# A change to a kernel

A Trainium2 kernel in Tile for eight cores. Each change is traced through the code before it is run; then its result is given, and at the end why.

## The inputs

From the reference program:

~~~python
D_MODEL = 1024
BATCH = 1
SEQ = 512
DEPTH = 1
D_RNN = D_MODEL
RNN_BLOCKS = 8
RNN_BLOCK_W = D_RNN // RNN_BLOCKS
CONV_RNN = 4
RG_LRU_C = 8.0
DIFF_HEADS = 4
DIFF_HEAD_DIM = 64
DIFF_QK = DIFF_HEADS * 2 * DIFF_HEAD_DIM
DIFF_WIDTH = DIFF_HEADS * 2 * DIFF_HEAD_DIM
FOX_HEADS = 8
FOX_HEAD_DIM = 64
FOX_WIDTH = FOX_HEADS * FOX_HEAD_DIM
N_BUCKETS = 32
MAX_EXACT = N_BUCKETS // 2
MAX_DISTANCE = 128
Q_BLOCK = 128
D_FF = ((8 * D_MODEL // 3 + 127) // 128) * 128
CONV_FFN = 3
N_BRANCH = 3
EPS = 1e-6
IN_WIDTHS = (D_RNN, D_RNN, DIFF_QK, DIFF_QK, DIFF_WIDTH, FOX_WIDTH, FOX_WIDTH, FOX_WIDTH, FOX_HEADS, N_BRANCH * D_MODEL)
N_IN = int(sum(IN_WIDTHS))
IN_SPLITS = tuple(int(v) for v in np.cumsum(IN_WIDTHS)[:-1])
kernel_name = "hybrid_rglru_diffattn_fox_gated_trunk"
~~~

The reference program's inputs, by name, type and shape, before any split over the cores:

~~~text
x: bfloat16 [1, 512, 1024]
norm1_g: bfloat16 [1, 1024]
w_in: bfloat16 [1, 1024, 8200]
rnn_conv_w: bfloat16 [1, 4, 1024]
rnn_conv_b: bfloat16 [1, 1024]
rg_w_r: bfloat16 [1, 8, 128, 128]
rg_b_r: bfloat16 [1, 1024]
rg_w_i: bfloat16 [1, 8, 128, 128]
rg_b_i: bfloat16 [1, 1024]
rg_a: bfloat16 [1, 1024]
diff_lq1: bfloat16 [1, 64]
diff_lk1: bfloat16 [1, 64]
diff_lq2: bfloat16 [1, 64]
diff_lk2: bfloat16 [1, 64]
diff_subln_g: bfloat16 [1, 128]
rel_bias: bfloat16 [32, 4]
fox_b_f: bfloat16 [1, 8]
gate_b: bfloat16 [1, 3, 1024]
w_br_rnn: bfloat16 [1, 1024, 1024]
w_br_diff: bfloat16 [1, 512, 1024]
w_br_fox: bfloat16 [1, 512, 1024]
w_out: bfloat16 [1, 1024, 1024]
norm2_g: bfloat16 [1, 1024]
ffn_up: bfloat16 [1, 1024, 5632]
ffn_conv_w: bfloat16 [1, 3, 5632]
ffn_conv_b: bfloat16 [1, 5632]
ffn_down: bfloat16 [1, 2816, 1024]
final_g: bfloat16 [1024]
~~~

## The kernel

This version passes the check below. Parts that the changes do not touch are left out, as marked.

~~~python
import math
import numpy as np
import ml_dtypes
import concourse.bass as bass
import concourse.tile as tile
from concourse import mybir
BF = mybir.dt.bfloat16
F32 = mybir.dt.float32
HF = mybir.dt.float16
A = mybir.AluOpType
AF = mybir.ActivationFunctionType
AX = mybir.AxisListType
C8 = ("core_a", "core_b", "hbm")
NEG = -1.0e30
LNEXP = "natural_log_exp_and_others"
TANHEXP = "exp_and_others"
def input_shard_spec():
    return {
        "rnn_conv_w": (None, None, C8),
        "rnn_conv_b": (None, C8),
        "rg_w_r": (None, C8, None, None),
        "rg_b_r": (None, C8),
# ... lines 23 to 27 left out
        "gate_b": (None, None, C8),
        "norm2_g": (None, C8),
        "final_g": (C8,),
        "w_br_rnn": (None, None, C8),
        "w_br_diff": (None, None, C8),
# ... lines 33 to 36 left out
def _bucket(n):
    if n < 16:
        return n
    v = 16 + int(np.float32(np.log(np.float32(n) / np.float32(16.0))) / np.float32(math.log(8.0)) * np.float32(16.0))
    return min(v, 31)
def _consts():
    i = np.arange(128)
# ... lines 44 to 56 left out
def kernel(tc, ins, outs):
    nc = tc.nc
    out = outs[0]
    ins = {k: v[tuple(slice(None) for _ in v.shape)] for k, v in ins.items()}
    pack, oh = _consts()
    pack_d = nc.inline_tensor(pack, name="cpack")
    oh_d = nc.inline_tensor(oh, name="coh")
    u_d = nc.dram_tensor("u_scratch", [1, 768], BF)
    NH = 2
    W = 512 // NH
    TH = 4 // NH
    LAM0 = 0.8 - 0.6 * math.exp(0.0)
    ROWS = [(0, 128), (128, 128), (256, 96)]
    with tc.sbuf_pool(name="const", bufs=1) as cp, tc.sbuf_pool(name="wts", bufs=1) as wp, \
# ... lines 71 to 73 left out
        x_t = [ap_.tile([128, 1024], BF, name=f"x_t{t}", tag=f"row{t}") for t in range(4)]
        xs = ins["x"][0].rearrange("(t p) c -> p t c", p=128)
        cpk = cp.tile([128, 4, 128], BF, name="cpk")
        mhalf = cp.tile([128, 8], F32, name="mhalf")
        nc.vector.memset(mhalf[:], -0.5)
        for t in (0, 1):
            nc.sync.dma_start(out=x_t[t][:], in_=xs[:, t, :])
        nc.scalar.dma_start(out=cpk[:, 0, :], in_=pack_d[:, 0:128])
        nc.scalar.preload_act_table_set(LNEXP)
        pid = nc.partition_id()
        w_in = ins["w_in"][0]
        def wslice(dst, src, off, n):
            nc.sync.dma_start(out=dst, in_=src[:, bass.ds(off, n)].rearrange("(k p) c -> p k c", p=128))
        w_v = wp.tile([128, 8, 193], BF, name="w_v")
        w_xr = wp.tile([128, 8, 128], BF, name="w_xr", tag="w_xr")
        wslice(w_v[:, :, 192:193], w_in, pid + 5120, 1)
        wslice(w_v[:, :, 0:128], w_in, (pid // 2) * 128 + 3072, 128)
        wslice(w_v[:, :, 128:192], w_in, pid * 64 + 4608, 64)
        for t in (3, 2):
            nc.sync.dma_start(out=x_t[t][:], in_=xs[:, t, :])
        wslice(w_xr[:], w_in, pid * 128, 128)
        bf_c = cp.tile([128, 1], BF, name="bf_c")
        nc.sync.dma_start(out=bf_c[:], in_=ins["fox_b_f"].to_broadcast([128, 1]))
        relc = cp.tile([33, 1], BF, name="relc")
        nc.vector.memset(relc[32:33, :], NEG)
        nc.sync.dma_start(out=relc[0:32, :], in_=ins["rel_bias"])
        oh_sb = cp.tile([33, 768], BF, name="oh_sb")
        nc.sync.dma_start(out=oh_sb[:], in_=oh_d[:, :])
        NP = 12
        prow = cp.tile([NP, 128], BF, name="prow")
        g1row = cp.tile([8, 128], BF, name="g1row")
        nc.gpsimd.dma_start(out=g1row[:], in_=ins["norm1_g"][0].rearrange("(a b) -> a b", b=128))
        nc.gpsimd.dma_start(out=prow[0:1, :], in_=ins["rg_a"])
        nc.gpsimd.dma_start(out=prow[1:5, :], in_=ins["rnn_conv_w"][0])
        nc.gpsimd.dma_start(out=prow[5:6, :], in_=ins["rnn_conv_b"])
        nc.gpsimd.dma_start(out=prow[6:7, :], in_=ins["rg_b_r"])
        nc.gpsimd.dma_start(out=prow[7:8, :], in_=ins["rg_b_i"])
        nc.gpsimd.dma_start(out=prow[8:11, :], in_=ins["gate_b"][0])
        nc.gpsimd.dma_start(out=prow[11:12, :], in_=ins["diff_subln_g"])
        BUFS = {"mm": 2, "s": 2, "t": 2, "o": 2}
        def psum(tag, shape=(128, 512), dt=F32):
            return pp.tile(list(shape), dt, name=tag, tag=tag, bufs=BUFS[tag])
        def mm_ps(shape=(128, 512)):
            return psum("mm", shape)
        yr_all = [rp.tile([128, 8, 256], HF, name=f"yr_all{c}") for c in range(2)]
        yd_all = [rp.tile([128, 8, 128], HF, name=f"yd_all{c}") for c in range(2)]
        yf_all = [rp.tile([64, 8, 256], HF, name=f"yf_all{c}") for c in range(2)]
        m_all = [rp.tile([128, 8, W], BF, name=f"m_all{c}") for c in range(NH)]
        x1_all = [rp.tile([128, 8, W], BF, name=f"x1_all{c}") for c in range(NH)]
        ss_all = [rp.tile([128, 8, TH], F32, name=f"ss_all{c}") for c in range(NH)]
        h_all = [[rp.tile([ROWS[j][1], 8, W], BF, name=f"h_all{c}_{j}") for j in range(3)] for c in range(NH)]
        x2_all = [rp.tile([128, 8, 128], BF, name=f"x2_all{t}") for t in range(4)]
        ss3_all = [rp.tile([128, 8, 1], F32, name=f"ss3_all{t}") for t in range(4)]
        shared = [*yr_all, *yd_all, *yf_all, *m_all, *x1_all, *ss_all, *[t for l in h_all for t in l], *x2_all, *ss3_all]
        with tc.collective(replica_groups=[list(range(8))], shared_outs=[t[:] for t in shared], sems=NH * 9 + 8) as cc:
            sem_i = [0]
            def ag(dst, src, pat="R p f -> S p R f"):
                k = sem_i[0]
                sem_i[0] += 1
                inc = cc.remote_dma_broadcast_einops(dst, src, remote_sem=cc.sems[k], repeat=pat)
                cc.wait_inc(cc.sems[k], inc, acquire=[dst])
            ident, anti, maskn, tri = (cpk[:, i, :] for i in range(4))
            def wtile(name, n=128, tag=None):
                return wp.tile([128, 8, n], BF, name=name, tag=tag or name)
            ident16 = cp.tile([128, 128], HF, name="ident16")
            onesb = cp.tile([128, 128], BF, name="onesb")
            nc.vector.memset(onesb[:], 1.0)
            wz = ap_.tile([128, 512], BF, name="wz", tag="kT")
            nc.vector.memset(wz[:], 0.0)
            ccol = ap_.tile([128, 4, 128], HF, name="ccol")
            nc.vector.memset(ccol[:], 0.0)
            qz = [ap_.tile([128, 256], HF, name=f"qz{c}") for c in range(2)]
            for c in range(2):
                nc.vector.memset(qz[c][:], 0.0)
            xp = ap_.tile([128, 515], HF, name="xp")
            nc.vector.memset(xp[:, 0:3], 0.0)
            qaug = ap_.tile([128, 512], HF, name="qaug")
            kaug = ap_.tile([128, 512], HF, name="kaug")
            nc.vector.memset(qaug[:], 0.0)
            for i in range(3):
                wps = psum("o", (128, 512))
                nc.tensor.matmul(wps[:], lhsT=onesb[:], rhs=wz[:], start=True, stop=True)
            ss = ap_.tile([128, 4], F32, name="ss")
            rstd = ap_.tile([128, 4], F32, name="rstd")
            diag = ap_.tile([128, 4, 128], HF, name="diag")
            hT = [ap_.tile([128, 2, 512], HF, name=f"hT{i}", tag=f"hT{i}") for i in range(4)]
            rb = ap_.tile([128, 512], HF, name="rb")
            ssb = ap_.tile([128, 4], F32, name="ssb")
            junk = [ap_.tile([128, 1024], BF, name="junk", tag=f"a{k}") for k in ("v", "2")]
            def stat(t):
                nc.scalar.activation(junk[0][:, 0:512], x_t[t][:, 0:512], AF.Square, scale=1.0 / 32, accum_out=ss[:, t:t + 1])
                nc.vector.scalar_tensor_tensor(junk[1][:, 0:512], x_t[t][:, 512:1024], 1.0 / 1024, x_t[t][:, 512:1024], A.mult, A.mult, accum_out=ssb[:, t:t + 1])
            def rstd1(h):
                h2 = slice(2 * h, 2 * h + 2)
                nc.vector.scalar_tensor_tensor(ss[:, h2], ss[:, h2], 1e-6, ssb[:, h2], A.add, A.add)
                nc.gpsimd.tensor_tensor(rstd[:, h2], ss[:, h2], mhalf[:, 0:2], A.pow)
            def mkdiag(t):
                nc.vector.tensor_scalar(diag[:, t, :], ident, rstd[:, t:t + 1], None, A.mult)
            def raw_t(t, tag, cut=4):
                pss = [psum(tag, (128, n, 128), BF) for n in (cut, 8 - cut)]
                for kd in range(8):
                    dst = pss[0][:, kd, :] if kd < cut else pss[1][:, kd - cut, :]
                    nc.tensor.transpose(dst, x_t[t][:, kd * 128:(kd + 1) * 128], ident)
                return pss
            def raw_evac(t, pss, cut=4):
                ts = slice(t * 128, (t + 1) * 128)
                for k0 in range(0, cut, 2):
                    n = min(2, cut - k0)
                    nc.vector.tensor_tensor(hT[k0 // 2][:, 0:n, ts], pss[0][:, k0:k0 + n, :],
                                            g1[:, k0:k0 + n].unsqueeze(2).to_broadcast([128, n, 128]), A.mult)
                for kd in range(cut, 8):
                    nc.scalar.activation(hT[kd // 2][:, kd % 2, ts], pss[1][:, kd - cut, :], AF.Copy, scale=g1[:, kd:kd + 1])
            g1 = cp.tile([128, 8], F32, name="g1")
            stat(0)
            h0 = raw_t(0, "mm")
            gps = psum("t", (128, 8), BF)
            nc.tensor.transpose(gps[:], g1row[:], ident[0:8, 0:8])
            nc.vector.tensor_copy(g1[:], gps[:])
# ... lines 192 to 196 left out
            for i in range(4):
                wps = psum("o", (128, 512))
                nc.tensor.matmul(wps[:], lhsT=onesb[:], rhs=wz[:], start=True, stop=True)
            def ls_a(e, zz):
                nc.vector.scalar_tensor_tensor(e, zz, -1.0, zz, A.mult, A.min)
                nc.scalar.activation(e, e, AF.Exp)
            def ls_b(e):
                nc.scalar.activation(e, e, AF.Ln, bias=1.0)
            def ls_c(dst, e, zz):
                nc.vector.scalar_tensor_tensor(dst, zz, 0.0, e, A.min, A.subtract)
            nc.vector.tensor_copy(ident16[:], ident)
            ident16 = ident16[:]
            mkdiag(0)
            mkdiag(1)
            w_dk, w_dq, w_fqk, w_gr = wtile("w_dk"), wtile("w_dq"), wtile("w_fqk"), wtile("w_gr")
            w_g = wp.tile([128, 8, 3, 128], BF, name="w_g")
            wslice(w_dk[:], w_in, (pid // 2) * 128 + 2560, 128)
            wr = wp.tile([128, 2, 128], BF, name="wr")
            nc.sync.dma_start(out=wr[:, 0, :], in_=ins["rg_w_r"][0, 0])
            nc.sync.dma_start(out=wr[:, 1, :], in_=ins["rg_w_i"][0, 0])
            wslice(w_dq[:], w_in, (pid // 2) * 128 + 2048, 128)
            nc.sync.dma_start(out=cpk[:, 1:4, :], in_=pack_d[:, 128:512].rearrange("p (a b) -> p a b", a=3))
            wslice(w_gr[:], w_in, pid * 128 + 1024, 128)
            wslice(w_fqk[:, :, 0:64], w_in, pid * 64 + 3584, 64)
            wslice(w_fqk[:, :, 64:128], w_in, pid * 64 + 4096, 64)
            z = ap_.tile([128, 4], F32, name="z")
            lqk = cp.tile([128, 4, 64], BF, name="lqk")
            for i, n in enumerate(("diff_lq1", "diff_lk1", "diff_lq2", "diff_lk2")):
                nc.gpsimd.dma_start(out=lqk[:, i, :], in_=ins[n].to_broadcast([128, 64]))
            nc.gpsimd.memset(qaug[64:65, :], -1.0)
            nc.gpsimd.memset(qaug[96:97, :], -1.0)
            ups = [ap_.tile([128, 2, 514], HF, name=f"up{j}") for j in range(3)]
            for u in ups:
                nc.gpsimd.memset(u[:, :, 0:2], 0.0)
            def proj(w, ps, ks=range(8), rhs=None):
                for kd in ks:
                    nc.tensor.matmul(ps, lhsT=w[:, kd, :], rhs=(hn(kd) if rhs is None else rhs(kd)), start=(kd == 0), stop=(kd == 7))
            hN = [ap_.tile([128, 2, 512], HF, name=f"hN{i}", tag=f"row{i}") for i in range(4)]
            def norm_h(i):
                nc.vector.tensor_tensor(hN[i][:], hT[i][:], rb[:].unsqueeze(1).to_broadcast([128, 2, 512]), A.mult)
            def hn(kd, sl=slice(None)):
                return hN[kd // 2][:, kd % 2, sl]
            vv = ap_.tile([128, 4, 192], HF, name="vv")
            def vproj(t, tag):
                ps = psum(tag, (128, 193))
                for kd in range(8):
                    nc.tensor.matmul(ps[:], lhsT=hT[kd // 2][:, kd % 2, t * 128:(t + 1) * 128], rhs=w_v[:, kd, :], start=(kd == 0), stop=(kd == 7))
                return ps
            def v_evac(t, ps):
                nc.scalar.activation(vv[:, t, :], ps[:, 0:192], AF.Copy, scale=rstd[:, t:t + 1])
            def z_evac(t, ps):
                nc.vector.scalar_tensor_tensor(z[:, t:t + 1], ps[:, 192:193], rstd[:, t:t + 1], bf_c[:, 0:1], A.mult, A.add)
            fpc = cp.tile([128, 6, 4], F32, name="fpc")
            fdiag = ap_.tile([128, 3, 3, 128], HF, name="fdiag")
            pc2 = cp.tile([128, 2], F32, name="pc2")
            g2c, fgc = pc2[:, 0:1], pc2[:, 1:2]
            gd = cp.tile([128, 128], BF, name="gd")
            def prep_ffn():
                p2s = psum("s", (128, 2), BF)
                nc.tensor.transpose(p2s[:], prow2[:], ident[0:2, 0:2])
                nc.vector.tensor_copy(pc2[:], p2s[:])
                fps = psum("s", (128, 6, 4), BF)
                for g in range(2):
                    for j, (o_, n) in enumerate(ROWS):
                        nc.tensor.transpose(fps[0:n, g * 3 + j, :], fprow[:, g, o_:o_ + n], ident[0:4, 0:4])
                nc.gpsimd.memset(fpc[:], 0.0)
                for g in range(2):
                    nc.vector.tensor_copy(fpc[:, 3 * g:3 * g + 2, :], fps[:, 3 * g:3 * g + 2, :])
                    nc.vector.tensor_copy(fpc[0:96, 3 * g + 2, :], fps[0:96, 3 * g + 2, :])
                for j in range(3):
                    for i in range(3):
                        nc.gpsimd.tensor_scalar(fdiag[:, j, i, :], ident, fpc[:, j, i:i + 1], None, A.mult)
            def prep_fg():
                nc.gpsimd.tensor_scalar(gd[:], ident, fgc, None, A.mult)
            v0 = vproj(0, "s")
            h3 = raw_t(3, "t", 6)
            stat(3)
            v1 = vproj(1, "s")
            raw_evac(3, h3, 6)
            h2 = raw_t(2, "o", 5)
            nc.scalar.activation(junk[0][:, 0:512], x_t[2][:, 0:512], AF.Square, scale=1.0 / 32, accum_out=ss[:, 2:3])
            raw_evac(2, h2, 5)
            nc.vector.scalar_tensor_tensor(junk[1][:, 0:512], x_t[2][:, 512:1024], 1.0 / 1024, x_t[2][:, 512:1024], A.mult, A.mult, accum_out=ssb[:, 2:3])
            rstd1(1)
            v3 = vproj(3, "mm")
            v2 = vproj(2, "mm")
            z_evac(0, v0)
            v_evac(0, v0)
            z_evac(1, v1)
            v_evac(1, v1)
            pps = psum("t", (128, NP), BF)
            nc.tensor.transpose(pps[:], prow[:], ident[0:NP, 0:NP])
            pc = cp.tile([128, NP], F32, name="pc")
            nc.vector.tensor_copy(pc[:], pps[:])
            cw, cb = pc[:, 1:5], pc[:, 5:6]
            lnh = cp.tile([128, 1], F32, name="lnh")
            nc.gpsimd.memset(lnh[:], math.log(0.5))
            cdiag = cp.tile([128, 4, 128], HF, name="cdiag")
            for j in range(4):
                nc.vector.tensor_scalar(cdiag[:, j, :], ident, cw[:, j:j + 1], None, A.mult)
            lsa = cp.tile([128, 1], F32, name="lsa")
            lse1 = cp.tile([128, 1], F32, name="lse1")
            ls_a(lse1[:], pc[:, 0:1])
            ls_b(lse1[:])
            pch = cp.tile([128, 5], F32, name="pch")
            nc.vector.tensor_scalar(pch[:], pc[:, 6:11], 0.5, None, A.mult)
            sgl = cp.tile([128, 1], F32, name="sgl")
            nc.vector.tensor_scalar(sgl[:], pc[:, 11:12], 1.0 - LAM0, None, A.mult)
            ls_c(lsa[:], lse1[:], pc[:, 0:1])
            sp4 = cp.tile([128, 2], F32, name="sp4")
            nc.vector.tensor_scalar(sp4[:, 0:1], lsa[:], 4.0, None, A.mult)
            nc.vector.tensor_scalar(sp4[:, 1:2], lsa[:], 8.0, None, A.mult)
            xr_ps = psum("t")
            hraw = lambda kd: hT[kd // 2][:, kd % 2, :]
            proj(w_xr, xr_ps[:], range(4), hraw)
            mkdiag(2)
            mkdiag(3)
            rps_ = psum("o")
            for t in range(4):
                nc.tensor.matmul(rps_[:, t * 128:(t + 1) * 128], lhsT=onesb[:], rhs=diag[:, t, :], start=True, stop=True)
            proj(w_xr, xr_ps[:], range(4, 8), hraw)
            nc.scalar.activation(rb[:], rps_[:], AF.Copy)
            z_evac(3, v3)
            v_evac(3, v3)
            z_evac(2, v2)
            v_evac(2, v2)
            lsg = ap_.tile([128, 4], F32, name="lsg")
            lse4 = ap_.tile([128, 4], F32, name="lse4")
            nc.vector.scalar_tensor_tensor(lse4[:], z[:], -1.0, z[:], A.mult, A.min)
            nc.vector.tensor_tensor(xp[:, 3:515], xr_ps[:], rb[:], A.mult)
            u_sb = cp.tile([1, 768], BF, name="u_sb")
            for lo, n in ((0, 512), (512, 256)):
                ups_ = psum("s", (1, n))
                nc.tensor.matmul(ups_[:], lhsT=relc[:], rhs=oh_sb[:, lo:lo + n], start=True, stop=True)
                nc.scalar.activation(u_sb[:, lo:lo + n], ups_[:], AF.Copy)
            nc.sync.dma_start(out=u_d[:, :], in_=u_sb[:])
            fprow = cp.tile([4, 2, 352], BF, name="fprow")
            nc.sync.dma_start(out=fprow[0:3], in_=ins["ffn_conv_w"][0].rearrange("j (g c) -> j g c", g=2)[:, :, bass.ds(pid * 352, 352)])
            nc.sync.dma_start(out=fprow[3:4], in_=ins["ffn_conv_b"].rearrange("j (g c) -> j g c", g=2)[:, :, bass.ds(pid * 352, 352)])
            prow2 = cp.tile([2, 128], BF, name="prow2")
            nc.sync.dma_start(out=prow2[0:1, :], in_=ins["norm2_g"])
            nc.sync.dma_start(out=prow2[1:2, :], in_=ins["final_g"].unsqueeze(0))
            wslice(w_g[:, :, 1, :], w_in, pid * 128 + (5128 + 1024), 128)
            hank = cp.tile([128, 512], BF, name="hank")
            hsrc = u_d[0, bass.ds(128 - (pid % 2) * 128, 640)]
            nc.sync.dma_start(out=hank[:], in_=bass.AP(hsrc.tensor, hsrc.offset, [[1, 128], [1, 512]]))
            for b in (0, 2):
                wslice(w_g[:, :, b, :], w_in, pid * 128 + (5128 + 1024 * b), 128)
            nc.scalar.activation(lse4[:], lse4[:], AF.Exp)
            nc.scalar.activation(lse4[:], lse4[:], AF.Ln, bias=1.0)
            nc.scalar.preload_act_table_set(TANHEXP)
            norm_h(0)
            dk_ps = mm_ps()
            proj(w_dk, dk_ps[:], range(4), hraw)
            ps = mm_ps()
            for j in range(4):
                nc.tensor.matmul(ps[:], lhsT=cdiag[:, j, :], rhs=xp[:, j:j + 512], start=(j == 0), stop=(j == 3))
            xcb = ap_.tile([128, 512], HF, name="xcb")
            nc.scalar.activation(xcb[:], ps[:], AF.Identity, bias=cb)
            norm_h(1)
            proj(w_dk, dk_ps[:], range(4, 7), hraw)
            tri_t = []
            for i in range(2):
                ps = psum("o")
                nc.tensor.matmul(ps[:], lhsT=wr[:, i, :], rhs=xcb[:], start=True, stop=True)
                tt = ap_.tile([128, 512], F32, name=f"tgate{i}", tag=f"tgate{i}")
                nc.scalar.activation(tt[:], ps[:], AF.Tanh, scale=0.5, bias=pch[:, i:i + 1])
                tri_t.append(tt)
            tr, ti = tri_t
            nc.scalar.preload_act_table_set(LNEXP)
            proj(w_dk, dk_ps[:], range(7, 8), hraw)
            kT = ap_.tile([128, 512], HF, name="kT", tag="kT")
            norm_h(2)
            nc.vector.tensor_tensor(kT[:], dk_ps[:], rb[:], A.mult)
            norm_h(3)
            prep_ffn()
            prep_fg()
            av = ap_.tile([128, 512], F32, name="av", tag="av")
            a2 = ap_.tile([128, 512], F32, name="a2", tag="a2")
            nc.scalar.activation(a2[:], tr[:], AF.Exp, scale=sp4[:, 1:2], bias=sp4[:, 1:2])
            ls_c(lsg[:], lse4[:], z[:])
            lsh = ap_.tile([128, 2, 4], HF, name="lsh")
            nc.vector.tensor_copy(lsh[:, 0, :], lsg[:])
            nc.vector.tensor_tensor(lsh[:, 1, :], lsg[:], lsh[:, 0, :], A.subtract)
            nc.vector.tensor_scalar(a2[:], a2[:], 1.0 - 2.0 ** -24, None, A.min)
            ps = mm_ps((128, 256))
            half_pe = pid % 2
            proj(w_dq, ps[:], rhs=lambda kd: hn(kd).rearrange("p (a b i) -> p a b i", a=2, b=2)[:, :, bass.ds(half_pe, 1), :].rearrange("p a b i -> p a (b i)"))
            nc.vector.tensor_scalar(qz[1][64:128, :], ps[64:128, :], 0.125, None, A.mult)
            nc.vector.tensor_scalar(qz[0][0:64, :], ps[0:64, :], 0.125, None, A.mult)
            def unit_s(L, score):
                s = psum("s", (128, L))
                score(s)
                nm = tp.tile([128, 1], F32, name="nm", bufs=4)
                nc.vector.tensor_reduce(nm[:], s[:], AX.X, A.max, negate=True)
                p = tp.tile([128, 512], HF, name="p", bufs=4)
                l = tp.tile([128, 1], F32, name="l", bufs=4)
                nc.scalar.activation(p[:, 0:L], s[:], AF.Exp, bias=nm[:], accum_out=l[:])
                return p, l
            def unit_r(u):
                rl = tp.tile([128, 1], F32, name="rl", bufs=4)
                nc.vector.reciprocal(rl[:], u[1][:])
                return u[0], rl
            def unit_t(L, p, rhs, dt, act):
                pt_ps = psum("t", (128, L), dt)
                for b in range(L // 128):
                    if dt == HF:
                        nc.tensor.transpose(pt_ps[:, b * 128:(b + 1) * 128], p[:, b * 128:(b + 1) * 128], rhs)
                    else:
                        nc.tensor.matmul(pt_ps[:, b * 128:(b + 1) * 128], lhsT=p[:, b * 128:(b + 1) * 128], rhs=rhs, start=True, stop=True)
                pt = tp.tile([128, 512], HF, name="pt", bufs=3)
                if act:
                    nc.scalar.activation(pt[:, 0:L], pt_ps[:], AF.Copy)
                else:
                    nc.vector.tensor_copy(pt[:, 0:L], pt_ps[:])
                return pt
            def d_s(a, c):
                L = 256 if a == 0 else 512
                off = 256 if a == 0 else 0
                def score(s):
                    nc.tensor.matmul(s[:], lhsT=qz[c][:, a * 128:(a + 1) * 128], rhs=kT[:, 0:L], start=True, stop=False)
                    nc.tensor.matmul(s[:], lhsT=anti, rhs=hank[:, off:off + L], start=False, stop=True)
                return unit_s(L, score)
            def d_t(a, u):
                return unit_t(256 if a == 0 else 512, u[0], ident16, HF, a == 1)
            def pv(o, pt, vcols, nb, swap=False):
                for b in range(nb):
                    x_, y_ = pt[:, b * 128:(b + 1) * 128], vv[:, b, vcols]
                    nc.tensor.matmul(o, lhsT=y_ if swap else x_, rhs=x_ if swap else y_, start=(b == 0), stop=(b == nb - 1))
            yd = [ap_.tile([128, 128], HF, name=f"yd{c}") for c in range(2)]
            def d_pv1(a, u, pt):
                o = psum("o", (128, 128))
                pv(o[:], pt, slice(0, 128), 2 + 2 * a)
                rc = tp.tile([128, 1], F32, name="rc")
                nc.vector.tensor_tensor(rc[:], u[1][:], lam[:], A.mult)
                o1 = tp.tile([128, 128], F32, name="o1")
                nc.vector.tensor_scalar(o1[:], o[:], rc[:], None, A.mult)
                return o1
            def d_pv0(a, u, pt, o1):
                o = psum("o", (128, 128))
                pv(o[:], pt, slice(0, 128), 2 + 2 * a)
                od = tp.tile([128, 128], F32, name="od")
                nc.vector.scalar_tensor_tensor(od[:], o[:], u[1][:], o1[:], A.mult, A.subtract)
                return od
            def d_sq(od):
                sso = tp.tile([128, 1], F32, name="sso")
                oj = tp.tile([128, 128], F32, name="oj")
                nc.scalar.activation(oj[:], od[:], AF.Square, scale=1.0 / math.sqrt(128.0), accum_out=sso[:])
                return sso
            def d_rs(sso):
                nc.vector.tensor_scalar(sso[:], sso[:], 1e-6, None, A.add)
                rso = tp.tile([128, 1], F32, name="rso")
                nc.gpsimd.tensor_tensor(rso[:], sso[:], mhalf[:, 0:1], A.pow)
                return rso
            def d_on(od, rso):
                on = tp.tile([128, 128], HF, name="on")
                nc.vector.tensor_scalar(on[:], od[:], rso[:], None, A.mult)
                return on
            def d_out(a, on):
                tps = psum("o", (128, 128), HF)
                nc.tensor.transpose(tps[:], on[:], ident16)
                nc.vector.tensor_scalar(yd[a][:], tps[:], sgl[:], None, A.mult)
                ag(yd_all[a][:], yd[a][:])
            yf = [ap_.tile([64, 256], HF, name=f"yf{c}") for c in range(2)]
            def f_s(i):
                L = 128 * (i + 1)
                def score(s):
                    nc.tensor.matmul(s[:], lhsT=qaug[:, i * 128:(i + 1) * 128], rhs=kaug[:, 0:L], start=True, stop=False)
                    nc.tensor.matmul(s[:, L - 128:L], lhsT=ident, rhs=maskn, start=False, stop=True)
                return unit_s(L, score)
            def f_r(u):
                p, rl = unit_r(u)
                dg = tp.tile([128, 128], HF, name="dgf", bufs=2)
                nc.vector.tensor_scalar(dg[:], ident, rl[:], None, A.mult)
                return p, dg
            def f_t(i, u):
                return unit_t(128 * (i + 1), u[0], u[1][:], F32, True)
            def f_pv(i, pt):
                o = psum("o", (64, 128))
                pv(o[:], pt, slice(128, 192), i + 1, swap=True)
                nc.vector.tensor_copy(yf[i // 2][:, (i % 2) * 128:(i % 2 + 1) * 128], o[:])
                if i % 2 == 1:
                    ag(yf_all[i // 2][:], yf[i // 2][:])
            tg = [ap_.tile([128, 512], HF, name=f"tg{b}") for b in range(3)]
            def gate(b, c):
                cs = slice(c * W, (c + 1) * W)
                ps = mm_ps((128, W))
                proj(w_g[:, :, b, :], ps[:], rhs=lambda kd: hn(kd, cs))
                nc.scalar.activation(tg[b][:, cs], ps[:], AF.Tanh, scale=0.5, bias=pch[:, 2 + b:3 + b])
            hr = ap_.tile([128, 512], F32, name="hr")
            gx = ap_.tile([128, 512], F32, name="gx", tag="hT0")
            gs = ap_.tile([128, 512], F32, name="gs", tag="hT1")
            def rnn_proj(c):
                cs = slice(c * W, (c + 1) * W)
                ps = mm_ps((128, W))
                proj(w_gr, ps[:], rhs=lambda kd: hn(kd, cs))
                nc.scalar.activation(gx[:, cs], ps[:], AF.Copy)
            def rnn_sq(c):
                cs = slice(c * W, (c + 1) * W)
                nc.scalar.activation(gs[:, cs], gx[:, cs], AF.Square, scale=math.sqrt(0.044715))
            def rnn_g1(c):
                cs = slice(c * W, (c + 1) * W)
                nc.vector.scalar_tensor_tensor(gs[:, cs], gs[:, cs], 1.0, gx[:, cs], A.add, A.mult)
            def rnn_tanh(c):
                cs = slice(c * W, (c + 1) * W)
                nc.scalar.activation(gs[:, cs], gs[:, cs], AF.Tanh, scale=math.sqrt(2.0 / math.pi))
                if c == 1:
                    nc.gpsimd.tensor_scalar(gs[:, cs], gs[:, cs], 1.0, None, A.add)
                    nc.gpsimd.tensor_tensor(gs[:, cs], gs[:, cs], gx[:, cs], A.mult)
            def rnn_g2(c):
                cs = slice(c * W, (c + 1) * W)
                nc.vector.scalar_tensor_tensor(gs[:, cs], gs[:, cs], 1.0, gx[:, cs], A.add, A.mult)
            def rnn_scan(c):
                cs = slice(c * W, (c + 1) * W)
                nc.vector.tensor_tensor_scan(hr[:, cs], av[:, cs], ix[:, cs], 0.0 if c == 0 else hr[:, c * W - 1:c * W], A.mult, A.add)
            def rnn_out(c):
                cs = slice(c * W, (c + 1) * W)
                yr = ap_.tile([128, W], HF, name=f"yr{c}")
                nc.vector.scalar_tensor_tensor(yr[:], gs[:, cs], 0.5, hr[:, cs], A.mult, A.mult)
                ag(yr_all[c][:], yr[:])
            w_brd = wp.tile([128, 4, 128], BF, name="w_brd")
            nc.sync.dma_start(out=w_brd[:], in_=ins["w_br_diff"][0].rearrange("(k p) c -> p k c", p=128))
            w_brr = wtile("w_brr", tag="w_xr")
            nc.sync.dma_start(out=w_brr[:], in_=ins["w_br_rnn"][0].rearrange("(k p) c -> p k c", p=128))
            w_brf = wp.tile([64, 8, 128], BF, name="w_brf")
            nc.sync.dma_start(out=w_brf[:], in_=ins["w_br_fox"][0].rearrange("(k p) c -> p k c", p=64))
            w_o = wtile("w_o", tag="w_dk")
            nc.sync.dma_start(out=w_o[:], in_=ins["w_out"][0].rearrange("(k p) c -> p k c", p=128))
            xo_sb = ap_.tile([128, 4, 128], BF, name="xo_sb")
            nc.sync.dma_start(out=xo_sb[:], in_=ins["x"][0][:, bass.ds(pid * 128, 128)].rearrange("(t p) c -> p t c", p=128))
            w_up = wp.tile([128, 8, 2, 352], BF, name="w_up")
            wslice(w_up[:, :, 0, :], ins["ffn_up"][0], pid * 352, 352)
            wslice(w_up[:, :, 1, :], ins["ffn_up"][0], pid * 352 + 2816, 352)
            w_dn = wp.tile([128, 8, 3, 128], BF, name="w_dn")
            dn = ins["ffn_down"][0].rearrange("(r q) c -> q r c", q=352)
            def load_dn(j):
                o_, n = ROWS[j]
                nc.gpsimd.dma_start(out=w_dn[0:n, :, j, :], in_=dn[o_:o_ + n])
            xoT = ap_.tile([128, 512], BF, name="xoT")
            fgb = cp.tile([128, 128], F32, name="fgb")
            xog = ap_.tile([128, 512], F32, name="xog", tag="hT2")
            g2h = cp.tile([128, 1], F32, name="g2h")
            def prep_xo():
                tps = psum("o", (128, 512), BF)
                for t in range(4):
                    nc.tensor.transpose(tps[:, t * 128:(t + 1) * 128], xo_sb[:, t, :], ident)
                nc.vector.tensor_copy(xoT[:], tps[:])
                nc.vector.tensor_scalar(xog[:], xoT[:], g2c, None, A.mult)
                nc.vector.tensor_scalar(g2h[:], g2c, 0.5, None, A.mult)
            def prep_fgb():
                gps = psum("o", (128, 128))
                nc.tensor.matmul(gps[:], lhsT=onesb[:], rhs=gd[:], start=True, stop=True)
                nc.vector.tensor_copy(fgb[:], gps[:])
            ydv = [y[:].rearrange("p (h b) i -> p h b i", b=2) for y in yd_all]
            bm = {}
            def branches_a(c):
                cs = slice(c * W, (c + 1) * W)
                m0 = ap_.tile([128, W], HF, name=f"m0_{c}")
                m1 = ap_.tile([128, W], HF, name=f"m1_{c}")
                def diff():
                    ps0 = mm_ps((128, W))
                    for h in range(4):
                        nc.tensor.matmul(ps0[:], lhsT=w_brd[:, h, :], rhs=ydv[c][:, h], start=(h == 0), stop=(h == 3))
                    nc.vector.scalar_tensor_tensor(m0[:], tg[1][:, cs], 1.0, ps0[:], A.add, A.mult)
                def rnn():
                    ps1 = mm_ps((128, W))
                    for r in range(8):
                        nc.tensor.matmul(ps1[:], lhsT=w_brr[:, r, :], rhs=yr_all[c][:, r, :], start=(r == 0), stop=(r == 7))
                    nc.vector.scalar_tensor_tensor(m1[:], tg[0][:, cs], 1.0, ps1[:], A.add, A.mult)
# ... lines 566 to 568 left out
            def branches_b(c):
                cs = slice(c * W, (c + 1) * W)
                m0, m1 = bm[c]
                nc.vector.tensor_tensor(m0[:], m0[:], m1[:], A.add)
                ps2 = mm_ps((128, W))
                for r in range(8):
                    nc.tensor.matmul(ps2[:], lhsT=w_brf[:, r, :], rhs=yf_all[c][:, r, :], start=(r == 0), stop=(r == 7))
                nc.vector.scalar_tensor_tensor(m1[:], tg[2][:, cs], 1.0, ps2[:], A.add, A.mult)
                mb = ap_.tile([128, W], BF, name=f"mb{c}")
                nc.vector.tensor_tensor(mb[:], m0[:], m1[:], A.add)
                ag(m_all[c][:], mb[:])
            x1n = ap_.tile([128, 4, 128], F32, name="x1n", tag="tgate0")
            x1_ = [None] * NH
            def x1_send(c):
                cs = slice(c * W, (c + 1) * W)
                ps = psum("o", (128, W))
                for r in range(8):
                    nc.tensor.matmul(ps[:], lhsT=w_o[:, r, :], rhs=m_all[c][:, r, :], start=(r == 0), stop=(r == 7))
                x1b = ap_.tile([128, W], BF, name=f"x1b{c}")
                nc.vector.scalar_tensor_tensor(x1b[:], ps[:], g2h[:], xog[:, cs], A.mult, A.add)
                ag(x1_all[c][:], x1b[:])
                x1 = ap_.tile([128, W], F32, name=f"x1_{c}", tag=f"mw0_{c}")
                nc.vector.scalar_tensor_tensor(x1[:], ps[:], 0.5, xoT[:, cs], A.mult, A.add)
                x1s = ap_.tile([128, W], HF, name=f"x1s{c}")
# ... lines 593 to 595 left out
            def ss_send(c, x1s):
                sps = psum("o", (128, TH))
                for t in range(TH):
                    nc.tensor.matmul(sps[:, t:t + 1], lhsT=x1s[:, t * 128:(t + 1) * 128], rhs=onesb[:, 0:1], start=True, stop=True)
                ssp = ap_.tile([128, TH], F32, name=f"ssp{c}")
                nc.scalar.activation(ssp[:], sps[:], AF.Copy)
                ag(ss_all[c][:], ssp[:])
            x1h_ = [None] * NH
            def x1_half(c):
                x1h_[c] = ap_.tile([128, W], HF, name=f"x1h{c}")
                nc.gpsimd.tensor_copy(x1h_[c][:], x1_[c][:])
            def x1_nat(c):
                x1h = x1h_[c]
                tps = psum("t", (128, W), HF)
                for t in range(TH):
                    nc.tensor.transpose(tps[:, t * 128:(t + 1) * 128], x1h[:, t * 128:(t + 1) * 128], ident16)
                nc.scalar.activation(x1n[:, c * TH:(c + 1) * TH, :].rearrange("p t c -> p (t c)"), tps[:], AF.Copy)
            rsb = [None] * NH
            dgs = [None] * NH
            def rstd2_a(c):
                ss2 = ap_.tile([128, TH], F32, name=f"ss2_{c}")
                nc.vector.tensor_reduce(ss2[:], ss_all[c][:].rearrange("p r t -> p t r"), AX.X, A.add)
                nc.vector.tensor_scalar(ss2[:], ss2[:], 1.0 / 1024, 1e-6, A.mult, A.add)
                rs2 = ap_.tile([128, TH], F32, name=f"rs2_{c}")
                nc.gpsimd.tensor_tensor(rs2[:], ss2[:], mhalf[:, 0:TH], A.pow)
                dgs[c] = []
                for t in range(TH):
                    dg = tp.tile([128, 128], HF, name="dg", bufs=4)
                    nc.vector.tensor_scalar(dg[:], ident, rs2[:, t:t + 1], None, A.mult)
                    dgs[c].append(dg)
            def rstd2_b(c):
                rps = psum("o", (128, W))
                for t in range(TH):
                    nc.tensor.matmul(rps[:, t * 128:(t + 1) * 128], lhsT=onesb[:], rhs=dgs[c][t][:], start=True, stop=True)
                r_ = ap_.tile([128, W], F32, name=f"rsb{c}", tag=f"mw1_{c}")
                nc.scalar.activation(r_[:], rps[:], AF.Copy)
                rsb[c] = r_
            def up_mm(c, j, gs_=(0, 1), ps=None):
                o_, n = ROWS[j]
                ps = ps if ps is not None else mm_ps((128, 2, W))
                for g in gs_:
                    for kd in range(8):
                        nc.tensor.matmul(ps[0:n, g, :], lhsT=w_up[:, kd, g, o_:o_ + n], rhs=x1_all[c][:, kd, :], start=(kd == 0), stop=(kd == 7))
                return ps
            def up_evac(c, j, ps):
                n, b = ROWS[j][1], c * W
                nc.vector.tensor_tensor(ups[j][0:n, :, 2 + b:2 + b + W], ps[0:n], rsb[c][0:n, :].unsqueeze(1).to_broadcast([n, 2, W]), A.mult)
            def taps(c, j):
                n, b = ROWS[j][1], c * W
                u, k = ups[j], 3 + j
                uv = tp.tile([128, W], HF, name="uv", bufs=3)
                nc.scalar.activation(uv[0:n, :], u[0:n, 1, 2 + b:2 + b + W], AF.Identity, scale=fpc[0:n, k, 2:3], bias=fpc[0:n, k, 3:4])
                nc.vector.scalar_tensor_tensor(uv[0:n, :], u[0:n, 1, 1 + b:1 + b + W], fpc[0:n, k, 1:2], uv[0:n, :], A.mult, A.add)
                nc.vector.scalar_tensor_tensor(uv[0:n, :], u[0:n, 1, b:b + W], fpc[0:n, k, 0:1], uv[0:n, :], A.mult, A.add)
                return uv
            def conv(c, j):
                n, b = ROWS[j][1], c * W
                u = ups[j]
                cps_ = psum("s", (128, W))
                for i in range(3):
                    nc.tensor.matmul(cps_[0:n, :], lhsT=fdiag[0:n, j, i, 0:n], rhs=u[0:n, 0, b + i:b + i + W], start=(i == 0), stop=(i == 2))
                ug = tp.tile([128, W], HF, name="ug", bufs=3)
                nc.scalar.activation(ug[0:n, :], cps_[0:n, :], AF.Gelu_apprx_tanh, bias=fpc[0:n, j, 3:4])
                return ug
            def hsend(c, j, ug, uv):
                n = ROWS[j][1]
                hh = ap_.tile([n, W], BF, name=f"hh{c}{j}")
                nc.vector.tensor_tensor(hh[:], ug[0:n, :], uv[0:n, :], A.mult)
                ag(h_all[c][j][:], hh[:])
            dps = [[None] * TH for _ in range(NH)]
            def down(c, j, ts=None):
                for t in (range(TH) if ts is None else ts):
                    if j == 0:
                        dps[c][t] = psum("to"[c], (128, 128))
                    for r in range(8):
                        nc.tensor.matmul(dps[c][t][:], lhsT=h_all[c][j][:, r, t * 128:(t + 1) * 128], rhs=w_dn[0:ROWS[j][1], r, j, :],
                                         start=(j == 0 and r == 0), stop=(j == 2 and r == 7))
            def x2_send(c, t):
                g = c * TH + t
                x2 = ap_.tile([128, 128], F32, name=f"x2_{g}", tag=f"x2_{g}")
                nc.vector.tensor_tensor(x2[:], dps[c][t][:], x1n[:, g, :], A.add)
                x2b = ap_.tile([128, 128], BF, name=f"x2b{g}")
                ss3 = ap_.tile([128, 1], F32, name=f"ss3_{g}")
                j2 = tp.tile([128, 128], F32, name="j2", tag="oj")
                nc.vector.tensor_tensor(x2b[:], x2[:], fgb[:], A.mult)
                nc.scalar.activation(j2[:], x2[:], AF.Square, scale=1.0 / 32, accum_out=ss3[:])
                ag(ss3_all[g][:], ss3[:])
                ag(x2_all[g][:], x2b[:])
            sd4_ = [None] * 4
            def final_s(g):
                j3 = tp.tile([128, 8], F32, name="j3")
                ss4 = ap_.tile([128, 1], F32, name=f"ss4_{g}")
                nc.scalar.activation(j3[:], ss3_all[g][:, :, 0], AF.Identity, bias=eps8[:], accum_out=ss4[:])
                sd4_[g] = ap_.tile([128, 1], F32, name=f"sd4_{g}")
                nc.scalar.activation(sd4_[g][:], ss4[:], AF.Sqrt)
            def final(g, act=False):
                rs4 = ap_.tile([128, 1], F32, name=f"rs4_{g}")
                nc.vector.reciprocal(rs4[:], sd4_[g][:])
                of_ = ap_.tile([128, 8, 128], BF, name=f"of{g}", tag=f"row{g}")
                if act:
                    nc.scalar.activation(of_[:], x2_all[g][:], AF.Copy, scale=rs4[:])
                else:
                    nc.vector.tensor_scalar(of_[:], x2_all[g][:], rs4[:], None, A.mult)
                nc.sync.dma_start(out=out[0, g * 128:(g + 1) * 128, :], in_=of_[:].rearrange("p r c -> p (r c)"))
            nc.scalar.activation(a2[:], a2[:], AF.Ln, scale=-1.0, bias=1.0)
            rnn_proj(0)
            nc.scalar.activation(a2[:], a2[:], AF.Exp, scale=0.5, bias=lnh[:])
            cps = psum("t", (128, 4))
            for v in range(2):
                nc.tensor.matmul(cps[:], lhsT=tri, rhs=lsh[:, v, :], start=(v == 0), stop=False)
                for t in range(3):
                    nc.tensor.matmul(cps[:, t + 1:4], lhsT=onesb[:], rhs=lsh[:, v, t:t + 1].to_broadcast([128, 3 - t]), start=False, stop=(v == 1 and t == 2))
            nc.vector.tensor_copy(ccol[:, :, 64:65], cps[:].unsqueeze(2))
            nc.vector.tensor_tensor(ccol[:, :, 96:97], cps[:].unsqueeze(2), ccol[:, :, 64:65], A.subtract)
            uA1 = d_s(0, 1)
            uA0 = d_s(0, 0)
            cck = psum("o")
            for t in range(4):
                nc.tensor.matmul(cck[:, t * 128:(t + 1) * 128], lhsT=ccol[:, t, :], rhs=ident16, start=True, stop=True)
            nc.scalar.activation(kaug[64:128, :], cck[64:128, :], AF.Copy)
            lprod = cp.tile([128, 2, 64], F32, name="lprod")
            nc.vector.tensor_tensor(lprod[:], lqk[:, 0:4:2, :], lqk[:, 1:4:2, :], A.mult)
            lsum = cp.tile([128, 2], F32, name="lsum")
            nc.vector.tensor_reduce(lsum[:], lprod[:], AX.X, A.add)
            lexp = cp.tile([128, 2], F32, name="lexp")
            nc.scalar.activation(lexp[:], lsum[:], AF.Exp)
            rnn_sq(0)
            fq_ps = mm_ps()
            proj(w_fqk, fq_ps[:])
            nc.scalar.preload_act_table_set(TANHEXP)
            ix = ap_.tile([128, 512], F32, name="ix")
# ... lines 727 to 729 left out
            lam = cp.tile([128, 1], F32, name="lam")
            nc.vector.tensor_tensor(lam[:], lexp[:, 0:1], lexp[:, 1:2], A.subtract)
            nc.vector.tensor_scalar(lam[:], lam[:], LAM0, None, A.add)
            nc.vector.tensor_scalar(qaug[0:64, :], fq_ps[0:64, :], 0.125, None, A.mult)
            nc.scalar.activation(kaug[0:64, :], fq_ps[64:128, :], AF.Copy)
            ptA1 = d_t(0, uA1)
            ptA0 = d_t(0, uA0)
# ... lines 737 to 796 left out
            eps8 = cp.tile([128, 1], F32, name="eps8")
            nc.gpsimd.memset(eps8[:], 1e-6 / 8)
            gdum = cp.tile([128, 1], F32, name="gdum")
# ... lines 800 to 867 left out
~~~

## The check

Each version is built for the chip and then run in the instruction-level simulator with its race detector on. The run must end, and the outputs must be finite and agree with the reference within bounds. A version can fail by a data race, a semaphore race, a deadlock, NaN or inf, wrong values, a read of memory that it has not written, or a refusal by the build. The simulator fills memory that was never written with NaN and refuses most reads of bytes that still belong to an earlier tile. Tile gives a tile its slot at its first write; tiles of one tag take their slots in the order in which the code first writes them, while other ready work may be reordered; a deadlock over slots is found when the kernel is built.

## Change 1, to the kernel above

~~~diff
--- before.py
+++ after.py
@@ -214,11 +214,15 @@
             wr = wp.tile([128, 2, 128], BF, name="wr")
             nc.sync.dma_start(out=wr[:, 0, :], in_=ins["rg_w_r"][0, 0])
             nc.sync.dma_start(out=wr[:, 1, :], in_=ins["rg_w_i"][0, 0])
+            fprow = cp.tile([4, 2, 352], BF, name="fprow")
+            nc.sync.dma_start(out=fprow[0:3], in_=ins["ffn_conv_w"][0].rearrange("j (g c) -> j g c", g=2)[:, :, bass.ds(pid * 352, 352)])
+            nc.sync.dma_start(out=fprow[3:4], in_=ins["ffn_conv_b"].rearrange("j (g c) -> j g c", g=2)[:, :, bass.ds(pid * 352, 352)])
+            prow2 = cp.tile([2, 128], BF, name="prow2")
+            nc.sync.dma_start(out=prow2[0:1, :], in_=ins["norm2_g"])
+            nc.sync.dma_start(out=prow2[1:2, :], in_=ins["final_g"].unsqueeze(0))
             wslice(w_dq[:], w_in, (pid // 2) * 128 + 2048, 128)
             nc.sync.dma_start(out=cpk[:, 1:4, :], in_=pack_d[:, 128:512].rearrange("p (a b) -> p a b", a=3))
             wslice(w_gr[:], w_in, pid * 128 + 1024, 128)
-            wslice(w_fqk[:, :, 0:64], w_in, pid * 64 + 3584, 64)
-            wslice(w_fqk[:, :, 64:128], w_in, pid * 64 + 4096, 64)
             z = ap_.tile([128, 4], F32, name="z")
             lqk = cp.tile([128, 4, 64], BF, name="lqk")
             for i, n in enumerate(("diff_lq1", "diff_lk1", "diff_lq2", "diff_lk2")):
@@ -280,10 +284,6 @@
             rstd1(1)
             v3 = vproj(3, "mm")
             v2 = vproj(2, "mm")
-            z_evac(0, v0)
-            v_evac(0, v0)
-            z_evac(1, v1)
-            v_evac(1, v1)
             pps = psum("t", (128, NP), BF)
             nc.tensor.transpose(pps[:], prow[:], ident[0:NP, 0:NP])
             pc = cp.tile([128, NP], F32, name="pc")
@@ -291,6 +291,31 @@
             cw, cb = pc[:, 1:5], pc[:, 5:6]
             lnh = cp.tile([128, 1], F32, name="lnh")
             nc.gpsimd.memset(lnh[:], math.log(0.5))
+            u_sb = cp.tile([1, 768], BF, name="u_sb")
+            for lo, n in ((0, 512), (512, 256)):
+                ups_ = psum("o", (1, n))
+                nc.tensor.matmul(ups_[:], lhsT=relc[:], rhs=oh_sb[:, lo:lo + n], start=True, stop=True)
+                nc.scalar.activation(u_sb[:, lo:lo + n], ups_[:], AF.Copy)
+            nc.sync.dma_start(out=u_d[:, :], in_=u_sb[:])
+            wslice(w_fqk[:, :, 0:64], w_in, pid * 64 + 3584, 64)
+            wslice(w_fqk[:, :, 64:128], w_in, pid * 64 + 4096, 64)
+            hank = cp.tile([128, 512], BF, name="hank")
+            hsrc = u_d[0, bass.ds(128 - (pid % 2) * 128, 640)]
+            nc.sync.dma_start(out=hank[:], in_=bass.AP(hsrc.tensor, hsrc.offset, [[1, 128], [1, 512]]))
+            wslice(w_g[:, :, 1, :], w_in, pid * 128 + (5128 + 1024), 128)
+            for b in (0, 2):
+                wslice(w_g[:, :, b, :], w_in, pid * 128 + (5128 + 1024 * b), 128)
+            z_evac(0, v0)
+            v_evac(0, v0)
+            z_evac(1, v1)
+            v_evac(1, v1)
+            mkdiag(2)
+            mkdiag(3)
+            z_evac(3, v3)
+            z_evac(2, v2)
+            lsg = ap_.tile([128, 4], F32, name="lsg")
+            lse4 = ap_.tile([128, 4], F32, name="lse4")
+            nc.vector.scalar_tensor_tensor(lse4[:], z[:], -1.0, z[:], A.mult, A.min)
             cdiag = cp.tile([128, 4, 128], HF, name="cdiag")
             for j in range(4):
                 nc.vector.tensor_scalar(cdiag[:, j, :], ident, cw[:, j:j + 1], None, A.mult)
@@ -298,6 +323,15 @@
             lse1 = cp.tile([128, 1], F32, name="lse1")
             ls_a(lse1[:], pc[:, 0:1])
             ls_b(lse1[:])
+            xr_ps = psum("t")
+            hraw = lambda kd: hT[kd // 2][:, kd % 2, :]
+            proj(w_xr, xr_ps[:], range(6), hraw)
+            rps_ = psum("o")
+            for t in range(4):
+                nc.tensor.matmul(rps_[:, t * 128:(t + 1) * 128], lhsT=onesb[:], rhs=diag[:, t, :], start=True, stop=True)
+            proj(w_xr, xr_ps[:], range(6, 8), hraw)
+            nc.scalar.activation(rb[:], rps_[:], AF.Copy)
+            nc.vector.tensor_tensor(xp[:, 3:515], xr_ps[:], rb[:], A.mult)
             pch = cp.tile([128, 5], F32, name="pch")
             nc.vector.tensor_scalar(pch[:], pc[:, 6:11], 0.5, None, A.mult)
             sgl = cp.tile([128, 1], F32, name="sgl")
@@ -306,45 +340,11 @@
             sp4 = cp.tile([128, 2], F32, name="sp4")
             nc.vector.tensor_scalar(sp4[:, 0:1], lsa[:], 4.0, None, A.mult)
             nc.vector.tensor_scalar(sp4[:, 1:2], lsa[:], 8.0, None, A.mult)
-            xr_ps = psum("t")
-            hraw = lambda kd: hT[kd // 2][:, kd % 2, :]
-            proj(w_xr, xr_ps[:], range(4), hraw)
-            mkdiag(2)
-            mkdiag(3)
-            rps_ = psum("o")
-            for t in range(4):
-                nc.tensor.matmul(rps_[:, t * 128:(t + 1) * 128], lhsT=onesb[:], rhs=diag[:, t, :], start=True, stop=True)
-            proj(w_xr, xr_ps[:], range(4, 8), hraw)
-            nc.scalar.activation(rb[:], rps_[:], AF.Copy)
-            z_evac(3, v3)
-            v_evac(3, v3)
-            z_evac(2, v2)
-            v_evac(2, v2)
-            lsg = ap_.tile([128, 4], F32, name="lsg")
-            lse4 = ap_.tile([128, 4], F32, name="lse4")
-            nc.vector.scalar_tensor_tensor(lse4[:], z[:], -1.0, z[:], A.mult, A.min)
-            nc.vector.tensor_tensor(xp[:, 3:515], xr_ps[:], rb[:], A.mult)
-            u_sb = cp.tile([1, 768], BF, name="u_sb")
-            for lo, n in ((0, 512), (512, 256)):
-                ups_ = psum("s", (1, n))
-                nc.tensor.matmul(ups_[:], lhsT=relc[:], rhs=oh_sb[:, lo:lo + n], start=True, stop=True)
-                nc.scalar.activation(u_sb[:, lo:lo + n], ups_[:], AF.Copy)
-            nc.sync.dma_start(out=u_d[:, :], in_=u_sb[:])
-            fprow = cp.tile([4, 2, 352], BF, name="fprow")
-            nc.sync.dma_start(out=fprow[0:3], in_=ins["ffn_conv_w"][0].rearrange("j (g c) -> j g c", g=2)[:, :, bass.ds(pid * 352, 352)])
-            nc.sync.dma_start(out=fprow[3:4], in_=ins["ffn_conv_b"].rearrange("j (g c) -> j g c", g=2)[:, :, bass.ds(pid * 352, 352)])
-            prow2 = cp.tile([2, 128], BF, name="prow2")
-            nc.sync.dma_start(out=prow2[0:1, :], in_=ins["norm2_g"])
-            nc.sync.dma_start(out=prow2[1:2, :], in_=ins["final_g"].unsqueeze(0))
-            wslice(w_g[:, :, 1, :], w_in, pid * 128 + (5128 + 1024), 128)
-            hank = cp.tile([128, 512], BF, name="hank")
-            hsrc = u_d[0, bass.ds(128 - (pid % 2) * 128, 640)]
-            nc.sync.dma_start(out=hank[:], in_=bass.AP(hsrc.tensor, hsrc.offset, [[1, 128], [1, 512]]))
-            for b in (0, 2):
-                wslice(w_g[:, :, b, :], w_in, pid * 128 + (5128 + 1024 * b), 128)
             nc.scalar.activation(lse4[:], lse4[:], AF.Exp)
             nc.scalar.activation(lse4[:], lse4[:], AF.Ln, bias=1.0)
             nc.scalar.preload_act_table_set(TANHEXP)
+            v_evac(3, v3)
+            v_evac(2, v2)
             norm_h(0)
             dk_ps = mm_ps()
             proj(w_dk, dk_ps[:], range(4), hraw)
@@ -367,10 +367,10 @@
             proj(w_dk, dk_ps[:], range(7, 8), hraw)
             kT = ap_.tile([128, 512], HF, name="kT", tag="kT")
             norm_h(2)
-            nc.vector.tensor_tensor(kT[:], dk_ps[:], rb[:], A.mult)
-            norm_h(3)
             prep_ffn()
             prep_fg()
+            norm_h(3)
+            nc.vector.tensor_tensor(kT[:], dk_ps[:], rb[:], A.mult)
             av = ap_.tile([128, 512], F32, name="av", tag="av")
             a2 = ap_.tile([128, 512], F32, name="a2", tag="a2")
             nc.scalar.activation(a2[:], tr[:], AF.Exp, scale=sp4[:, 1:2], bias=sp4[:, 1:2])
~~~

### Trace

1. Hunks in order.
- Weights: `fprow`, `prow2` and their four sync DMAs move up; the two `w_fqk` loads leave.
- After `v2`: the `z_evac`/`v_evac` pairs for 0 and 1 leave.
- After `lnh`: the `u_sb` loop enters with `psum("o", (1, n))` instead of "s"; then the `u_d` store, `w_fqk`, `hank`, `w_g`, the evacuations of 0 and 1, `mkdiag(2)`, `mkdiag(3)`, `z_evac(3)`, `z_evac(2)`, `lsg`, `lse4`.
- After `ls_b`: `xr_ps` ("t", split 6+2), `rps_` ("o"), `rb`, `xp`.
- The old copies are removed; `v_evac(3)`, `v_evac(2)` go behind the TANHEXP preload.
- `prep_ffn`, `prep_fg` and `norm_h(3)` now precede the `kT` write.

2. Tag "o", two slots. The order is h2 (two tiles), `ups_` n=512, `ups_` n=256, `rps_`, then two gate tiles. Does any claim wait on something later? The first two need `raw_evac(2, h2, 5)`, which is earlier. `rps_` needs the first `ups_` freed by its copy into `u_sb[:, 0:512]`, also earlier. The gates need the second `ups_` and `rps_`, freed by the copies into `u_sb[:, 512:768]` and `rb`. Every release precedes its claim. Size: 512 fp32 is 2048 bytes, one bank.

3. Tag "s": v0 and v1 hold both slots. The next printed claims are `p2s` and `fps` in `prep_ffn`. Both evacuations of v0 and v1 come well before, so moving `ups_` off "s" removes pressure there, and the later evacuations block nothing.

4. Tag "mm": v3 and v2 hold both slots, and their last readers are now `v_evac(3)` and `v_evac(2)`, behind the Exp and Ln of `lse4`. Could `dk_ps = mm_ps()` be claimed before they run? It is written after both. The Ln chain needs `z` columns 0 to 3, whose four `z_evac` calls need only v tiles, `rstd` and `bf_c`; nothing in it needs `dk_ps`. `dk_ps` takes v3's slot and the conv `ps` takes v2's. `dk_ps` now lives past `prep_ffn`, which uses "s" only, and the third "mm" claim, the `w_dq` projection, follows the `kT` write. No cycle forms.

5. Tag "t": h3 takes two, then `pps`, then `xr_ps`. `xr_ps` needs an h3 release by `raw_evac(3, h3, 6)`, already written. `pps` is freed by the `pc` copy. Closed.

6. Accumulation of `xr_ps`: `range(6)` issues kd=0 with start, middle kd=3 with neither flag, and kd=5 ends without stop; `range(6, 8)` issues 6 and 7, the latter with stop. The `rps_` starts between them might clear its bits. They sit in another tag's bank, and the Trainium skill's PSUM page limits the clearing to the output's own 2 KiB bank. The partial sum survives.

7. `rb` and `xp`: `rps_` reads all four `diag` slices. Slices 0 and 1 come from the earlier `mkdiag`; 2 and 3 now come before `cdiag`, after `rstd1(1)`. `rb` is written before `xp` multiplies it, and `xp[:, 0:3]` was zeroed. The convolution reads columns j to j+511, j=3 ending at 514: covered.

8. `hank` reads `u_d` sooner: two `w_fqk` DMAs now separate store and load, where five stood. Was distance the protection? Sharing a queue does not order them: the Trainium skill's DMA page says a reader must wait for the first DMA's completion semaphore. The order must therefore come from Tile's dependency on the `u_d` access, since five unrelated DMAs supply no such wait either. Both accesses still name the `u_d` tensor, store first. The last element is 128+127+511=766, below 768, and the two `u_sb` pieces cover 0 to 767.

9. First reads. `fprow` rows 0:3 and 3 and both `prow2` rows are loaded before `prep_ffn`. `relc` and `oh_sb` are loaded at the top. `pc` precedes `cdiag`, `pch` and `sgl`; `pch` still precedes the gates. `w_fqk` and `w_g` load before their projections. `kT` is written before `d_s`. `lsg` is first written by `ls_c`, after `lse4`.

10. ScalarE and VectorE share the v banks: `z_evac` reads column 192 on VectorE and `v_evac` reads 0:192 on ScalarE. Reads against reads collide on this chip, but Tile serializes same-bank pairs of two engines within a tensor, so separating the calls adds no overlap. Tables: Exp and Ln stay before the TANHEXP preload; the moved `v_evac` calls are Copy, which every set holds.

11. Row tags: `hN` takes the `x_t` slots; all `stat` and `raw_t` readers precede `norm_h`. `norm_h(3)` needs only `hT[3]` and `rb`, so its swap with `kT` changes no value. Space: the same tiles with the same shapes.

12. No fault follows from the printed lines. The riskiest access is the closer `hank` load, closed by both DMAs naming `u_d` in store-then-load order; next is `dk_ps` behind the delayed `v_evac` calls, which are written before it. The forecast is a pass.

Verdict before the run: it passes the check (chance of passing: 88 in 100).

### Result

The version passed the check.

## Why change 1 passed

A near version deadlocked:

~~~text
concourse.bass_interp.DeadlockException: Deadlock detected!
Tile s_393 (needed by I-394, InstMatmult from kernel.py::297) is waiting for a slot of tag 's' (without tag= or offset=, a tile's tag is its name) of pool 'ps' (bufs=2); all of that tag's slots are held by s_313, s_334.
Tile w_brr_544 (needed by I-545, InstDMACopy from kernel.py::520) is waiting for a slot of tag 'w_xr' of pool 'wts' (bufs=1); all of that tag's slots are held by w_xr_133.
Tile w_o_548 (needed by I-549, InstDMACopy from kernel.py::524) is waiting for a slot of tag 'w_dk' of pool 'wts' (bufs=1); all of that tag's slots are held by w_dk_272.
[cut]
~~~

From that version to this one:

~~~diff
--- before.py
+++ after.py
@@ -294,5 +294,5 @@
             u_sb = cp.tile([1, 768], BF, name="u_sb")
             for lo, n in ((0, 512), (512, 256)):
-                ups_ = psum("s", (1, n))
+                ups_ = psum("o", (1, n))
                 nc.tensor.matmul(ups_[:], lhsT=relc[:], rhs=oh_sb[:, lo:lo + n], start=True, stop=True)
                 nc.scalar.activation(u_sb[:, lo:lo + n], ups_[:], AF.Copy)
~~~

The place where the change could most easily have broken is the `u_sb` loop, which now stands before the first two `v` tiles are evacuated. `v0 = vproj(0, "s")` and `v1 = vproj(1, "s")` fill both slots of tag "s" (`BUFS` gives 2), and their last readers, `z_evac` and `v_evac` for 0 and 1, are now written after the loop. The line that keeps it right is `ups_ = psum("o", (1, n))`. Both "o" slots were last taken by `h2 = raw_t(2, "o", 5)`, whose readers in `raw_evac(2, h2, 5)` come earlier, so the loop's tiles get slots.

The near version differs only there, with `psum("s", (1, n))`. Its message says tile `s_393`, needed by an `InstMatmult`, waits for tag 's' while `s_313` and `s_334` hold all slots. Its line 297 is the loop's matmul (the hunk above starts at line 294), so `s_393` is an `ups_`; the last two "s" tiles written before the loop are `v0` and `v1`, so they are the holders and `s_393` is the first `ups_`. Tiles of one tag are placed in written order and each slot is freed only after its last reader; `tc.manual_schedule` keeps ScalarE in written order, so `v_evac(0)` and `v_evac(1)` stand behind the loop's copy into `u_sb`, which needs the matmul: the matmul waits on readers that stand behind it. The 'w_xr' and 'w_dk' lines are likely knock-on waits. In the passing kernel before the change, the loop also used "s" but stood after all four evacuations, which protected it.

On a chip. No chip run of this version is shown, and a pass in the simulator leaves that open.

The trace in hindsight. The forecast was right. Steps 2 and 3 decide it: step 2 finds each "o" release written before its claim, and step 3 says v0 and v1 hold both "s" slots and that moving `ups_` off "s" "removes pressure there". That is correct but mild: with "s" the build deadlocks, as the near version shows.

Step 8 is right in its count, "where five stood": before the change the `u_d` store and the `hank` load had two `fprow`, two `prow2` and one `w_g` load between them, which is five, so the count holds; the two `w_fqk` loads now between them are also counted rightly. 

The result settles, for the simulator, the doubts over the `u_d` order, the "mm" tag and the split of `xr_ps`.

To carry over. When a block that takes a PSUM tile is moved ahead of evacuations, list which tiles hold every slot of its tag at the new place and check that their last readers are written before it.
